# A change to a kernel

A Trainium2 kernel in Tile. Each change is traced through the code before it is run; then its result is given, and at the end why.

## The inputs

From the reference program:

~~~python
D_MODEL = 1024
BATCH = 1
SEQ = 1024
DEPTH = 1
DEC_BATCH = 1
DEC_SEQ = 32
PAST_LEN = 256
CHUNK = 64
N_HEADS = 8
HEAD_DIM = 64
SB_WIDTH = N_HEADS * HEAD_DIM
CONV_WIDTH = 512
CONV_K = 3
PLE_DIM = 256
D_FF = 4 * D_MODEL
Q_BLOCK = 128
EPS = 1e-6
SPLITS = tuple(int(s) for s in np.cumsum([SB_WIDTH, SB_WIDTH, SB_WIDTH, CONV_WIDTH, CONV_WIDTH, CONV_WIDTH, D_MODEL]))
N_PROJ = 3 * SB_WIDTH + 3 * CONV_WIDTH + 2 * D_MODEL
kernel_name = "stick_breaking_shortconv_griffin_step"
_drawn_inputs = setup_inputs
def setup_inputs(seed: int = 0) -> dict:
    key = jax.random.key(seed)
    ks = jax.random.split(key, 24)
    f32 = jnp.float32
    n = lambda k, shape, s: jax.random.normal(k, shape, f32) * s
    return {
        "x_prompt": n(ks[0], (BATCH, SEQ, D_MODEL), 1.0),
        "x_sample": n(ks[1], (DEC_BATCH, DEC_SEQ, D_MODEL), 1.0),
        "p_prompt": n(ks[2], (DEPTH, BATCH, SEQ, PLE_DIM), 1.0),
        "p_sample": n(ks[3], (DEPTH, DEC_BATCH, DEC_SEQ, PLE_DIM), 1.0),
        "cache_k": n(ks[4], (DEPTH, DEC_BATCH, PAST_LEN, N_HEADS, HEAD_DIM), 1.0),
        "cache_v": n(ks[5], (DEPTH, DEC_BATCH, PAST_LEN, N_HEADS, HEAD_DIM), 1.0),
        "cache_conv": n(ks[6], (DEPTH, DEC_BATCH, CONV_K - 1, CONV_WIDTH), 1.0),
        "g_mix": 1.0 + n(ks[7], (DEPTH, D_MODEL), 0.02),
        "w_in": n(ks[8], (DEPTH, D_MODEL, N_PROJ), D_MODEL ** -0.5),
        "conv_w": n(ks[9], (DEPTH, CONV_K, CONV_WIDTH), CONV_K ** -0.5),
        "w_attn_out": n(ks[10], (DEPTH, SB_WIDTH, D_MODEL), SB_WIDTH ** -0.5),
        "w_conv_out": n(ks[11], (DEPTH, CONV_WIDTH, D_MODEL), CONV_WIDTH ** -0.5),
        "w_o": n(ks[12], (DEPTH, D_MODEL, D_MODEL), D_MODEL ** -0.5),
        "g_ffn": 1.0 + n(ks[13], (DEPTH, D_MODEL), 0.02),
        "w_up": n(ks[14], (DEPTH, D_MODEL, D_FF), D_MODEL ** -0.5),
        "w_down": n(ks[15], (DEPTH, D_FF, D_MODEL), D_FF ** -0.5),
        "g_ple": 1.0 + n(ks[16], (DEPTH, D_MODEL), 0.02),
        "w_ple_gate": n(ks[17], (DEPTH, D_MODEL, D_MODEL), D_MODEL ** -0.5),
        "w_ple": n(ks[18], (DEPTH, PLE_DIM, D_MODEL), PLE_DIM ** -0.5),
        "g_final": 1.0 + n(ks[19], (D_MODEL,), 0.02),
    }
def setup_inputs(seed=0):
    import zlib
    import numpy as np
    out = dict(_drawn_inputs(seed))
    spreads = {}
    factors = {'g_ffn': 3.448, 'g_ple': 8.0, 'g_final': 2.839}
    for name, (base, spread) in spreads.items():
        noise = np.random.default_rng([zlib.crc32(name.encode()), seed]).standard_normal(out[name].shape)
        drawn = base * np.exp(spread * noise) if base else spread * noise
        out[name] = __import__('jax').numpy.asarray(drawn.astype(out[name].dtype))
    for name, factor in factors.items():
        out[name] = (out[name] * factor).astype(out[name].dtype)
    return out
~~~

## The kernel

This version passes the check below. Parts that the changes do not touch are left out, as marked.

~~~python
from contextlib import ExitStack
from functools import partial
import concourse.bass as bass
import concourse.tile as tile
from concourse import mybir
from concourse.masks import make_identity
from concourse._compat import with_exitstack
F32 = mybir.dt.float32
F32R = mybir.dt.float32r
AF = mybir.ActivationFunctionType
ALU = mybir.AluOpType
PSUM = bass.MemoryType.PSUM
P = 128
D = 1024
KD = D // P
SEQ = 1024
DEC = 32
T = SEQ + DEC
TT = T // 3
NTT = 3
PAST = 256
NH = 8
HD = 64
SB = 512
CW = 512
PLE = 256
DFF = 4096
NSET_ = DFF // (2 * P)
EPS = 1e-6
HALVES = ("B11", "B21", "B22", "T1", "T2", "T3", "T4")
NBUF = 34
RB = 4
# ... lines 33 to 41 stand in the diff
ORDER = "LSAFBFG"
START = 2.5
MM = {mybir.EngineType.Activation, mybir.EngineType.PE, mybir.EngineType.DVE, mybir.EngineType.Pool}
@with_exitstack
def tile_step(
    ctx: ExitStack,
    tc: tile.TileContext,
    xf, xr_, pT, ckT, cache_v, vecs,
    w_in, w_attn_out, w_conv_out, w_o, w_up, w_down, w_ple_gate, w_ple,
    y_main, y_last, k_out, v_out, v_sample, conv_out,
):
    nc = tc.nc
    cpool = ctx.enter_context(tc.tile_pool(name="cpool", bufs=1))
    bpool = ctx.enter_context(tc.tile_pool(name="bpool", bufs=NBUF))
    wraw = ctx.enter_context(tc.tile_pool(name="wraw", bufs=RB))
    wsp = ctx.enter_context(tc.tile_pool(name="wsp", bufs=2))
    dpool = ctx.enter_context(tc.tile_pool(name="dpool", bufs=1, space=bass.MemoryType.DRAM))
    def blk(name, dt=F32, shape=None):
        return bpool.tile(shape or [P, T], dt, tag="B", name=name)
    ts = [slice(t * TT, (t + 1) * TT) for t in range(NTT)]
    ident = cpool.tile([P, P], F32, name="ident")
    make_identity(nc, ident)
    ones = cpool.tile([P, P], F32, name="ones")
    nc.vector.memset(ones, 1.0)
    eps_t = cpool.tile([P, 1], F32, name="eps_t")
    nc.vector.memset(eps_t, EPS)
    keep = cpool.tile([P, DEC], F32, name="keep")
    drop = cpool.tile([P, DEC], F32, name="drop")
    for m_, a_, b_ in ((keep, 1.0, 0.0), (drop, 0.0, 1.0)):
        nc.gpsimd.memset(m_, a_)
        for p_ in range(4):
            r_ = m_[32 * p_ : 32 * p_ + 32, :]
            nc.gpsimd.affine_select(
                r_, r_, pattern=[[-1, DEC]], compare_op=ALU.is_gt, fill=b_, base=0, channel_multiplier=1
            )
    vecT = cpool.tile([P, 52], F32, name="vecT")
    nc.scalar.dma_start(vecT, vecs)
    gmix, gffn, gple, gfin = (vecT[:, 8 * j : 8 * j + 8] for j in range(4))
    cwT = vecT[:, 32:44]
    ccT = vecT[:, 44:52]
    def raw_w(w, n, kb, name):
        raw = wraw.tile([P, kb, P], F32, tag="raw", name=f"raw_{name}")
        nc.sync.dma_start(raw, w[n])
        return raw
    def load_w(w, n, kb, name, raw=None):
        if raw is None:
# ... lines 88 to 91 left out
        nc.vector.tensor_tensor(lo, raw, hi.bitcast(F32), op=ALU.subtract)
        return hi, lo
    def gemm(ps, w, c0, xh, xl, cols, order=None):
# ... lines 95 to 97 left out
            wh, wl = hi[:, k, c0 : c0 + P], lo[:, k, c0 : c0 + P]
            nc.tensor.matmul(ps, wh, xh[k][:, cols], start=(k == order[0]), stop=False)
            nc.tensor.matmul(ps, wh, xl[k][:, cols], start=False, stop=False)
            nc.tensor.matmul(ps, wl, xh[k][:, cols], start=False, stop=(k == order[-1]))
    def split(src, name):
        h = blk(f"{name}h", F32R)
        l = blk(f"{name}l", F32R)
        nc.scalar.copy(h, src)
        nc.vector.tensor_tensor(l, src, h.bitcast(F32), op=ALU.subtract)
        return h, l
    TH = T // 2
    TQ = TH // 2
    halves = [slice(0, TH), slice(TH, T)]
    quarters = [slice(t * TQ, (t + 1) * TQ) for t in range(4)]
    oper = {k: [None] * 4 for k in ("B11", "B12", "B21", "B22", "T1", "T2", "T3", "T4")}
    add, sub = ALU.add, ALU.subtract
    dve, pool = nc.vector.tensor_tensor, nc.gpsimd.tensor_tensor
    raws, ws, side = {}, {}, []
    wpool, pools, turn = [None], [], [0]
    spare_ps = []
    def group(name, n=TT):
        if spare_ps:
            return spare_ps.pop(0)[:, :n]
        p_ = pools[turn[0] % len(pools)]
        turn[0] += 1
        return p_.tile([P, 384], F32, tag="g", name=name)[:, :n]
    def operand(k, j):
        oper[k][j] = d = blk(f"{k}_{j}", F32R, [P, 2, TH])
        return d
    def mix(out, a, g, b, op):
        nc.vector.scalar_tensor_tensor(out, a, g, b, op0=ALU.mult, op1=op)
    def part_t(k, j, src):
        d = operand(k, j)
        nc.scalar.copy(d[:, 0, :], src)
        dve(d[:, 1, :], src, d[:, 0, :].bitcast(F32), op=sub)
    def half_w(src, name):
        h = wpool[0].tile([P, 4, P], F32R, tag="sh", name=f"sh{name}", bufs=SHB)
        nc.scalar.copy(h, src)
        l = wpool[0].tile([P, 4, P], F32R, tag="sl", name=f"sl{name}", bufs=SHB)
        dve(l, src, h.bitcast(F32), op=sub)
        return h, l
    def even_odd(w):
        return [tuple(x[:, i::2, :] for x in w) for i in range(2)]
    def fetch_pair(s_, w, n):
        raws[s_] = [raw_w(w, i, KD, f"{s_}_{i - n}") for i in (n, n + 1)]
# ... lines 143 to 151 stand in the diff
            w.update(zip(("A11", "A12"), even_odd(load_w(None, 0, KD, f"{s_}", raw=r1))))
# ... lines 153 to 162 stand in the diff
            if g is not first or s_ not in held_p:
                steps.setdefault(n, []).append(g)
        for n in range(max(at) + 1):
            for f in steps.get(n, ()):
                f()
            yield
    held_p, c11 = {}, {}
    early_raw, early_w = {}, {}
    def early_fetch(s_, w, n):
        early_raw[s_] = raw_w(w, n, KD, f"e{s_}")
    def early_split(s_):
        early_w[s_] = even_odd(load_w(None, 0, KD, f"e{s_}", raw=early_raw.pop(s_)))
    def early_first(s_, t):
        p_ = early_ps[s_, t] = products(f"e{s_}_{t}", ((early_w[s_][0], "B11"),), quarters[t])
        nc.scalar.copy(held_p[s_][:, quarters[t]], p_)
    def early_second(s_, t):
        p_ = early_ps.pop((s_, t))
        products("", ((early_w[s_][1], "B21"),), quarters[t], p_)
        return p_
    early_ps = {}
    def products(name, terms, c, p_=None, ks=range(4), first=None, last=True):
        new = p_ is None if first is None else first
        if p_ is None:
            p_ = group(f"ps_{name}", TQ)
        n = 0
        for (wh, wl), b in terms:
            for k in ks:
                o, z = oper[b][k], last and n == len(ks) * len(terms) - 1
                on = dict(skip_group_check=not (new and last))
                nc.tensor.matmul(p_, wh[:, k, :], o[:, 0, c], start=new and n == 0, stop=False, **on)
                nc.tensor.matmul(p_, wh[:, k, :], o[:, 1, c], start=False, stop=False, **on)
                nc.tensor.matmul(p_, wl[:, k, :], o[:, 0, c], start=False, stop=z, **on)
                n += 1
        return p_
    def seven(s_, m1, m2, last, after=None):
        after = after or {}
        w = ws.pop(s_)
        u2, s5 = ([wpool[0].tile([P, TQ], F32, tag=k, name=f"{k}_{s_}{t}") for t in range(2)] for k in ("u2", "s5"))
        q = [(t, quarters[t], quarters[2 + t]) for t in range(2)]
        x, z = [None] * 2, [None] * 2
        def product(a, b, t, on=None):
            return products(f"{a}{s_}_{t}", ((w[a], b),), quarters[t], on)
        def done(k):
            after.get(k, int)()
        if s_ in held_p:
# ... lines 208 to 212 left out
            for t, a, b in q:
                x[t] = product("S2", "T2", t)
                nc.scalar.copy(u2[t], x[t])
                dve(s5[t], s5[t], p1[t], op=sub)
                yield
        else:
# ... lines 219 to 231 left out
            for t, a, b in q:
                dve(m1[:, a], product("A12", "B21", t), p1[t], op=add)
                yield
            done("11")
        for t, a, b in q:
            product("S3", "T3", t, x[t])
            if s_ in held_p:
                dve(u2[t], u2[t], p1[t], op=add)
            dve(m2[:, b], x[t], s5[t], op=sub)
            yield
        done("22")
        for t, a, b in q:
            product("S4", "B22", t, z[t])
            dve(m1[:, b], u2[t], z[t], op=sub)
            yield
        done("12")
        for t, a, b in q:
            product("A22", "T4", t, x[t])
            if s_ in held_p:
                dve(m2[:, a], x[t], p1[t], op=add)
                last(m2, a)
            else:
                last(m2, a, x[t])
            yield
            if t == 0:
                done("near")
        held_p.pop(s_, None)
        done("21")
    def after(n, *gens):
        for _ in range(n):
            yield
        for g in gens:
            yield from g
    def call(f, *a):
        f(*a)
        yield
    def run(body):
        for _ in body:
            for g in list(side):
                if next(g, g) is g:
                    side.remove(g)
# ... lines 273 to 309 left out
    def parts_x(h, c, fs=(0, 2, 4, 6, 1, 3, 5, 7)):
        for f in fs:
# ... lines 312 to 316 left out
            mix(d[:, 1, c], src, g, d[:, 0, c].bitcast(F32), sub)
    def sums_x():
        x = [dict(x11=xw[0][j][:, 0, :], x21=xw[0][j][:, 1, :], x12=xw[1][j][:, 0, :], x22=xw[1][j][:, 1, :]) for j in range(4)]
        g = [(gmix[:, 2 * j : 2 * j + 1], gmix[:, 2 * j + 1 : 2 * j + 2]) for j in range(4)]
        def scaled_t3(j):
            nc.scalar.activation(x[j]["x12"], x[j]["x12"], AF.Copy, scale=g[j][0])
            mix(x[j]["x22"], x[j]["x22"], g[j][1], x[j]["x12"], sub)
        def t1(j):
            mix(x[j]["x12"], x[j]["x11"], g[j][0], x[j]["x12"], sub)
        def t2(j):
            mix(x[j]["x11"], x[j]["x11"], g[j][0], x[j]["x22"], add)
        def t4(j):
            mix(x[j]["x21"], x[j]["x21"], g[j][1], x[j]["x11"], sub)
# ... lines 330 to 335 left out
        near, far = (0, 1), (2, 3)
        each(scaled_t3, near)
# ... lines 338 to 341 left out
        for k in ("T1", "T3"):
            parts(k, near)
            yield
            parts(k, far)
            yield
        each(t2)
        yield
        yield
        parts("T2", near)
        each(t4, near)
        yield
        parts("T2", far)
        each(t4, far)
        for i in range(3):
            load_rows(i)
        yield
        parts("T4", near)
        yield
        parts("T4", far)
    def spread(r9, dst, q0):
        w = min(3 * P, T - q0 * P)
        pr = tps.tile([P, 512], F32, tag="tp", name="pr")
        for i in range(q0, q0 + 3):
            n = P if i < 8 else DEC
            dg = cpool.tile([P, P], F32, tag="dg", name="dg", bufs=3)
            nc.vector.tensor_scalar(dg, ident, r9[:, i : i + 1], None, op0=ALU.mult)
            nc.tensor.matmul(pr[:, (i - q0) * P : (i - q0) * P + n], ones, dg[:, :n], start=True, stop=True)
        if dst is not None:
            nc.scalar.copy(dst[:, q0 * P : q0 * P + w], pr[:, :w])
        return pr[:, :w]
    def stats_x():
        nc.vector.memset(ssq, 1.0)
        for i in range(9):
            n = P if i < 8 else DEC
            r = rows[i % 3][:n, :]
            nc.scalar.activation(r, r, AF.Square, accum_out=ssq[:n, i : i + 1])
            if i < 6:
                load_rows(i + 3)
            for _ in range(3 if i in (2, 5) else 1):
                yield
        nc.scalar.activation(rst, ssq, AF.Sqrt, bias=eps_t, scale=1.0 / D)
        nc.vector.reciprocal(rst, rst)
        for _ in range(3):
            yield
        for q0 in (0, 3, 6):
            spread(rst, rs, q0)
    gd = dpool.tile([16, P, T], F32, name="gd")
    NSET = DFF // (2 * P)
    NCH = 2
    NP_ = NSET // NCH
# ... lines 392 to 397 stand in the diff
    qd = dpool.tile([4, P, 2, SEQ], F32, name="qd")
    kd = dpool.tile([4, 2, P, SEQ], F32, name="kd")
    vd = dpool.tile([4, 2, P, 8 * P], F32, name="vd")
    cvd = dpool.tile([4, 2, P, T], F32, name="cvd")
    ed = dpool.tile([KD, P, T], F32, name="ed")
    oT = []
    ch, cl = [], []
    st, cst = {}, {}
    qsT, ksT, vsT = ([cpool.tile(sh, F32, name=f"{nm}s{p}") for p in range(4)] for nm, sh in (("q", [P, DEC]), ("k", [P, DEC]), ("v", [P, P])))
    for p_ in range(4):
        nc.gpsimd.memset(vsT[p_], 0.0)
    vlast = cpool.tile([64, 4, 2, 4], F32, name="vlast")
    def feed(units):
        got = {}
        def fetch(upto):
            for i in range(len(units)):
                if i <= upto and i not in got:
                    got[i] = units[i][0]()
        fetch(1)
        w = units[0][1](got[0])
        yield
        for i, (_, _, body, (at, ahead), then) in enumerate(units):
            it, n, last = body(w), 0, i + 1 == len(units)
            while True:
                if n == at:
                    fetch(i + ahead)
                if n == then and not last:
                    w = units[i + 1][1](got[i + 1])
                size = next(it, it)
                if size is it:
                    break
                n += 1
                yield size
    def scaled(m, by=None):
        if by is None:
            dve(m, m, rs, op=ALU.mult)
        else:
            nc.vector.scalar_tensor_tensor(m, m, by, rs, op0=ALU.mult, op1=ALU.mult)
    def keys_or_queries(nm, p, m):
        scaled(m, HD**-0.5 if nm == "q" else None)
        yield
        yield
        d = [qd[p, :, i, :] if nm == "q" else kd[p, i] for i in range(2)]
        h = blk(f"{nm}h{p}", F32R, [P, SEQ])
        nc.scalar.copy(h, m[:, :SEQ])
        nc.scalar.copy((qsT if nm == "q" else ksT)[p], m[:, SEQ:])
        nc.sync.dma_start(d[0], h.bitcast(F32))
        if nm == "k":
            nc.sync.dma_start(k_out[p], m)
            for _ in range(4):
# ... lines 448 to 450 left out
        dve(l.bitcast(F32R), l, h.bitcast(F32), op=sub)
        nc.sync.dma_start(d[1], l)
        yield
    def values(p, m):
        scaled(m)
        for _ in range(3):
# ... lines 457 to 460 left out
        dve(dv[:, 1:], m[:, : SEQ - 1], m[:, 1:SEQ], op=sub)
# ... lines 462 to 470 left out
        for q0 in (0, 4):
            pt = tps.tile([P, 4, P], F32, tag="tp", name=f"pt_v{p}_{q0}")
            for i in range(4):
                nc.tensor.transpose(pt[:, i, :], dv[:, (q0 + i) * P : (q0 + i + 1) * P], ident)
            for j in range(2):
                h, src = vs[j][:, q0 : q0 + 4, 0:64], pt[:, :, 64 * j : 64 * j + 64]
                nc.scalar.copy(h, src)
                dve(vs[j][:, q0 : q0 + 4, 64:128], src, h.bitcast(F32), op=sub)
# ... lines 479 to 481 left out
    def conv_in(nb, m):
# ... lines 483 to 488 left out
        nc.sync.dma_start(conv_out[nb, 1], u[:, T - 2 :])
# ... lines 490 to 498 left out
        mix(y[:, 1:], u[:, : T - 1], w1, y[:, 1:], add)
        nc.vector.tensor_scalar(s, e[:, 0:2], w0, None, op0=ALU.mult)
        mix(s, e[:, 1:3], w1, s, add)
        yield
        mix(y[:, 2:], u[:, : T - 2], w0, y[:, 2:], add)
        mix(y[:, SEQ : SEQ + 2], e[:, 2:4], w2, s, add)
        yield
    def conv_gate(nb, m):
# ... lines 507 to 509 left out
        for _ in range(3):
# ... lines 511 to 515 left out
        dve(m.bitcast(F32R), m, h.bitcast(F32), op=sub)
# ... lines 517 to 525 left out
    def follow(nm, n, ms, wait=0):
        gens = []
        for p, m in zip((n, n + 1), ms):
# ... lines 529 to 532 left out
            elif nm == "cc":
                cst["cc", p] = m
                gens.append(call(scaled, m))
            else:
                gens.append({"cx": conv_in, "cb": conv_gate, "g": gate_done}[nm](p, m))
        side.extend([after(wait, gens[0]), after(wait + {"v": 6, "cx": 8, "cb": 7, "g": 3}.get(nm, 1), gens[1])])
    def first_gates():
# ... lines 540 to 548 left out
        for n, (s_, i, t) in enumerate(order):
# ... lines 550 to 564 left out
            if n == 4:
                side.append(sums_x())
            elif n in (6, 7):
                prepare_plain("i1", n - 6)
            elif n == 8:
                fetch_in(2)
                side.append(prepare("i2"))
# ... lines 572 to 574 left out
    def second_parts(a):
# ... lines 576 to 578 left out
        for _ in range(4):
            yield
        for i in range(2):
# ... lines 582 to 584 left out
            mix(d[:, 1, :], r[:, i, :], g, d[:, 0, :].bitcast(F32), sub)
# ... lines 586 to 588 left out
    def gate_group(n, w, sg, t):
        ps, q = group(f"ps_g{n}_{t}", TQ), quarters[t % 2]
# ... lines 591 to 608 left out
    def put(gen, size, count):
        plan.extend([(size, partial(next, gen, None))] * count)
# ... lines 611 to 620 left out
    def plan_gates(ns):
        for n in ns[:-2]:
            i = len(plan)
            hook(i - 32, partial(gate_fetch, n))
            hook(i - 12, partial(gate_split, n))
            for t in range(4):
                put(gate_pieces(n, t), 0.25, 4)
            hook(len(plan), partial(gate_store, n))
        i = len(plan)
        for n in ns[-2:]:
            hook(i - 32, partial(gate_fetch, n))
        hook(i - 12, partial(gate_split, ns[-2]))
        hook(i + 2, partial(gate_split, ns[-1]))
        for c in range(2):
            for j, n in enumerate(ns[-2:]):
                for t in (2 * c, 2 * c + 1):
                    put(gate_pieces(n, t), 0.25, 4)
                    if c:
                        hook(len(plan), partial(p_split, 2 * j + t - 2), partial(conv_part, 2 * j + t - 2))
                if c:
                    hook(len(plan), partial(gate_store, n))
# ... lines 642 to 648 left out
    def p_split(i):
# ... lines 650 to 654 left out
        dve(pl[f][:, c], praw[f][:, c], ph[f][:, c].bitcast(F32), op=sub)
    ew = {}
    def embed_fetch(g):
        raw = ew[g] = wraw.tile([P, 8, P], F32, tag="raw", name=f"raw_pw{g}")
# ... lines 659 to 682 left out
    live = {}
# ... lines 684 to 705 left out
        live[p, j, i] = r, L
# ... lines 707 to 722 left out
    def flip(p, j, i):
        nm = f"{p}{j}{i}"
        r, _ = live.pop((p, j, i))
        c, u = i // 2, i % 2
        if u == 0:
            live["A"] = [[None, None], [None, None]]
            for s_ in range(2):
# ... lines 730 to 732 left out
                for hl in range(2):
                    if nblk == 4:
                        a = blk(f"at{nm}{hl}{s_}", F32R, [P, 4, 256])
                    else:
                        a = apool.tile([P, 2, 256], F32R, tag="A2", name=f"at{nm}{hl}{s_}", bufs=2)
# ... lines 738 to 756 left out
    def gather(p, j, c):
# ... lines 758 to 775 left out
        pending.append(partial(nc.vector.scalar_tensor_tensor, out, av[0:64, :], end, lo, op0=add, op1=add))
# ... lines 777 to 780 left out
    def conv_part(i):
        for j, to in enumerate((ch, cl)):
# ... lines 783 to 785 left out
    full = [slice(0, T)]
# ... lines 787 to 799 left out
    def branch_low(b):
        nm, n = b
        lo = wsp.tile([P, 4, P], F32R, tag="wlo", name=f"wlo_o{nm}{n}")
        dve(lo, fetched[b][0], made[b].bitcast(F32), op=sub)
# ... lines 804 to 815 left out
    def branch_group(b, t):
# ... lines 817 to 819 left out
        made[b, t] = ps = group(f"ps_o{nm}{n}_{t}")
# ... lines 821 to 824 left out
    def merge_add(n, c):
        dve(mg[n][:, c], mg[n][:, c], fetched["a", n][1][:, c], op=add)
# ... lines 827 to 831 left out
    def merge_low(n, c):
        dve(ml[n][:, c], mg[n][:, c], mh[n][:, c].bitcast(F32), op=sub)
# ... lines 834 to 839 left out
    def conv_low(n):
        w = cw[n]
        dve(w[:, 1], fetched["c", n][0], w[:, 0].bitcast(F32), op=sub)
# ... lines 843 to 845 left out
    def conv_pieces(n):
        w = cw.pop(n)
        for c in ts:
            ps = group(f"ps_oc{n}_{c.start}")
# ... lines 850 to 856 left out
    def plan_rest():
# ... lines 858 to 861 left out
        hook(i0 - 40, partial(embed_fetch, 0), partial(embed_fetch, 1))
        hook(i0 - 6, partial(embed_split, 0))
        hook(i0 + 2, partial(embed_split, 1))
        while ne < e_ or nc_ < c_:
# ... lines 866 to 868 left out
            else:
                n = nc_ // 12
                if nc_ % 12 == 0:
                    i = len(plan)
                    hook(i - 28, partial(branch_fetch, ("c", n)))
                    hook(i - 9, partial(conv_high, n))
                    hook(i - 7, partial(conv_low, n))
                    hook(i - 5, partial(conv_gates, n))
                put(cs[n][1], 0.165, 1)
                nc_ += 1
    SEQ_B = [("c", CFILL)]
# ... lines 880 to 889 left out
    def branches():
        seq = SEQ_B
        for i, b in enumerate(seq):
            prev, nxt = seq[i - 1] if i else None, seq[i + 1] if i + 1 < len(seq) else None
            if i + 2 < len(seq):
                branch_fetch(seq[i + 2])
            else:
                wo_fetch(i + 2 - len(seq))
# ... lines 898 to 943 left out
    total = sum(size for size, _ in plan)
# ... lines 945 to 965 left out
    with tc.manual_schedule(engines=MM):
        nc.scalar.preload_act_table_set("sqrt_and_others")
        run(first_gates())
        for s_ in range(2, len(SETS)):
            nm, n = SETS[s_]
            if s_ == 2:
                side.append(after(1, stats_x()))
            elif s_ == 4:
                nc.scalar.preload_act_table_set("sigmoid_and_others")
            if s_ + 1 < len(SETS):
                side.append(prepare(f"i{s_ + 1}", AT_IN))
            else:
                side.extend([after(4, second_parts(0)), after(6, second_parts(1)), after(4, call(hooks_to, -20)), after(10, call(hooks_to, 0))])
            if s_ + 2 < len(SETS):
                side.append(after(5, call(fetch_in, s_ + 2)))
            m = blk(f"m1_i{s_}"), blk(f"m2_i{s_}")
            run(seven(f"i{s_}", *m, copy_of))
# ... lines 983 to 989 left out
        while side:
# ... lines 991 to 1000 left out
    def samples():
# ... lines 1002 to 1008 left out
        s, r = blk("ss", F32, [P, 2, LK]), blk("sr", F32, [P, 2, LK])
# ... lines 1010 to 1019 left out
        for j in range(2):
            pt = turned([P, 4, P], f"pas{j}")
            for a, (s0, n) in enumerate(((0, P), (P, P), (PAST, DEC))):
                nc.tensor.transpose(pt[:n, a, :], s[:, j, s0 : s0 + n], ident)
            at = blk(f"ats{j}", F32, [P, 3, P])
            nc.gpsimd.memset(at[:, 2, :], 0.0)
            nc.scalar.copy(at[:, 0:2, :], pt[:, 0:2, :])
            nc.scalar.copy(at[:DEC, 2, :], pt[:DEC, 2, :])
            ats.append(at)
# ... lines 1029 to 1045 left out
    splits = {}
    for p in range(3):
        for i in range(4):
            splits.setdefault(LAST - 21 + 4 * p + i, []).append((p, slice(264 * i, 264 * i + 264)))
    def spare(n):
        scan, turn, held, new = blocks_at(n - 1), blocks_at(n - 2), blocks_at(n - 3), blocks_at(n)
# ... lines 1052 to 1055 left out
        u += 0.42 * len(splits.get(n - 1, ()))
        return u / 2.93
    def shares():
        base = [spare(n) + 0.25 * (n < 2) for n in range(LAST + 2)]
        lo, hi = -2.0, 2.0
        for _ in range(50):
# ... lines 1062 to 1072 left out
    def split_high(p, c):
# ... lines 1074 to 1077 left out
        split_low.append(partial(dve, ol[p][:, c], oT[p][:, c], oh[p][:, c].bitcast(F32), op=sub))
    with tc.manual_schedule(engines=MM):
        queries(0, 0, 0)
        queries(0, 0, 1)
        for i, m in enumerate(last_m[1]):
            nc.sync.dma_start(gd[last_m[0] + i], m)
        for n in range(LAST + 3):
# ... lines 1085 to 1089 left out
            if n < LAST:
                i = steps[n][2]
                if i % 2 == 0 and n + 4 < LAST:
                    p_, j_, i_ = steps[n + 4]
                    queries(p_, j_, i_ // 2)
                if i == 2 and n + 8 < LAST:
                    keys_values(*steps[n + 8][:2])
            for op in ORDER:
# ... lines 1098 to 1109 left out
                elif op == "F" and n < LAST + 2:
                    done_f += 1
                    fill(share[n] + (share[n + 1] - share[n]) * done_f / nf)
                    if done_f == 1 and n in SAMPLE_AT:
                        next(sample, None)
                elif op == "G" and n >= 3 and steps[n - 3][2] % 2 == 1:
                    p, j, i_ = steps[n - 3]
                    gather(p, j, i_ // 2)
                elif op in "AB" and 2 <= n <= LAST + 1:
                    if op == "A":
                        parts = flip(*steps[n - 2])
                    next(parts, None)
            for p, c in splits.get(n, ()):
# ... lines 1123 to 1130 left out
        split_high(3, slice(768, T))
# ... lines 1132 to 1135 left out
    fpool = wpool[0] = c_mlp.enter_context(tc.tile_pool(name="fpool", bufs=2))
    pools[:] = [gps, gps2, gps2]
    turn[0] = 0
    def row_rms(src, r9, blocks, name, square=False):
        ps = tps.tile([P, 512], F32, tag="tp", name=f"ps_{name}")
        for i in blocks:
            m = P if i < 8 else DEC
            nc.tensor.matmul(ps[:m, i : i + 1], src[:, i * P : i * P + m], ones[:, 0:1], start=True, stop=True)
        b0, b1 = blocks[0], min(8, blocks[-1] + 1)
        for m, a, b in ((P, b0, b1), (DEC, 8, blocks[-1] + 1)):
            if a >= b:
                continue
            if square:
                nc.vector.tensor_scalar(r9[:m, a:b], ps[:m, a:b], 1.0 / D, EPS, op0=ALU.mult, op1=ALU.add)
# ... lines 1150 to 1159 left out
    ssq1 = blk("ssq1")
# ... lines 1161 to 1169 left out
    def sums(j, e, o):
# ... lines 1171 to 1176 left out
        mix(t2, x22, go, t1, ALU.add)
# ... lines 1178 to 1181 left out
    def fetch_t(j, pair):
# ... lines 1183 to 1186 left out
        raw_t[j].update({f"T{2 * pair + i + 1}": t_[:, i, :] for i in range(2)})
    def part_raw(k, j):
        part_t(k, j, raw_t[j][k])
    def fetch_up(s_):
# ... lines 1191 to 1202 left out
    def wo_low(n):
        raw, hi = wo[n]
        lo = wsp.tile([P, KD, P], F32R, tag="wlo", name=f"wlo_wo{n}")
        dve(lo, raw, hi.bitcast(F32), op=sub)
        wo[n] = hi, lo
    def wo_group(n, t, ks, ps=None):
        if ps is None:
            ps = wo[n, t] = group(f"ps_wo{n}_{t}")
# ... lines 1211 to 1215 left out
    def wo_post(n, t):
        dve(xs[n][:, ts[t]], wo.pop((n, t)), xs[n][:, ts[t]], op=add)
    def wo_after(n):
        x1.append(xs[n])
        nc.sync.dma_start(xd[n], xs[n])
        operands(n)
        q = ssq1 if n == 0 else blk(f"sq{n}")
        nc.scalar.square(q, xs[n])
        if n:
            (dve if n == KD - 1 else pool)(ssq1, ssq1, q, op=add)
    def wo_sums(n):
        if n % 2 and n < KD - 1:
            for k, src in sums(n // 2, x1[n - 1], x1[n]).items():
                nc.sync.dma_start(td["T1 T2 T3 T4".split().index(k)][n // 2], src)
    def output_projection():
        for n in range(KD):
            if n + 2 < KD:
                wo_fetch(n + 2)
            else:
                early_up(n + 2 - KD)
            if n + 1 < KD:
                wo_high(n + 1)
            else:
                early_split("u0")
            if n == 0:
                branch_post(("a", KD - 1), 2)
                for t in range(NTT):
                    wo_group(0, t, range(KD - 1))
                merge_add(KD - 1, ts[2])
                merge_high(KD - 1, ts[2])
                merge_low(KD - 1, ts[2])
                wo_low(1)
                for t in range(NTT):
                    wo_group(0, t, [KD - 1], wo[0, t])
                    wo_post(0, t)
                continue
            wo_group(n, 0, range(KD))
            if n > 1:
                wo_post(n - 1, 2)
            if n + 1 < KD:
                wo_low(n + 1)
            wo_after(n - 1)
            wo_group(n, 1, range(KD))
            wo_post(n, 0)
            wo_sums(n - 1)
# ... lines 1261 to 1273 stand in the diff
        for i in range(0, T, 132):
            nc.vector.reciprocal(rs2[:, i : i + 132], rs2[:, i : i + 132])
            yield
    bh, bl = [None] * KD, [None] * KD
    def relu2(m, c, src=None):
        nc.scalar.activation(m[:, c], m[:, c] if src is None else src, AF.Relu)
    def square(m, c):
        nc.scalar.square(m[:, c], m[:, c])
    def mid_sums(s_, m1, m2):
        a, b = halves
        ta, tb = blk(f"ta{s_}", F32, [P, 2, TH]), blk(f"tb{s_}", F32, [P, 2, TH])
        dve(ta[:, 0, :], m1[:, a], m1[:, b], op=sub)
        nc.sync.dma_start(md("T1", s_), ta[:, 0, :])
        dve(m1[:, b], m2[:, b], m1[:, b], op=sub)
        nc.sync.dma_start(md("T3", s_), m1[:, b])
        dve(ta[:, 1, :], m1[:, b], m1[:, a], op=add)
        nc.sync.dma_start(md("T2", s_), ta[:, 1, :])
        yield
        dve(tb[:, 0, :], m2[:, a], ta[:, 1, :], op=sub)
# ... lines 1293 to 1299 stand in the diff
                if i % 2 == 0:
                    pair, out = (blk(f"{c}{i}", F32, [P, 2, TH]) for c in ("pe", "ce"))
                held_p[s_], c11[i] = pair[:, i % 2, :], out[:, i % 2, :]
            for t in range(2):
                if k == "P":
                    early_first(s_, t)
# ... lines 1306 to 1312 stand in the diff
                nc.scalar.square(c11[i], c11[i])
                nc.sync.dma_start(md("B11", i), c11.pop(i))
    def up_set(s_):
        m1, m2 = blk(f"m1_{s_}"), blk(f"m2_{s_}")
        if s_ < NEARLY:
            nc.sync.dma_start(m1[:, halves[0]], md("B11", s_))
        sums_ = mid_sums(s_, m1, m2)
        def done(m, i, c, key):
            square(m, halves[c])
            nc.sync.dma_start(md(key, s_), m[:, halves[c]])
        def c11():
            relu2(m1, halves[0])
            done(m1, 0, 0, "B11")
        def c22():
            relu2(m2, halves[1])
            done(m2, 1, 1, "B22")
        def c12():
            relu2(m1, halves[1])
# ... lines 1331 to 1338 stand in the diff
    )
    ND = NCH * 7 * 4
    dws, opd, mraw, sw, dt_ = {}, {}, {}, {}, {}
    def unit(u):
        c, r = divmod(u, 28)
        i, n2 = divmod(r, 4)
        return c, i, n2
    def quarter_w(to, a, b, c, n2):
        n = 2 * n2 + a
        nc.sync.dma_start(to, w_down[n, b][:, c * NP_ : (c + 1) * NP_, :])
    def fetch_w(u):
        c, i, n2 = unit(u)
        k = SEVEN[i][0]
        raw = dws[u] = wraw.tile([P, NP_, P], F32, tag="raw", name=f"raw_dn{u}")
        a, b = {"P2": (0, 1), "P5": (1, 1), "P4": (1, 1), "P3": (0, 1)}.get(k, (0, 0))
        quarter_w(raw, a, b, c, n2)
        if k == "P5":
            sw[n2] = swp.tile([P, T], F32, tag="sw", name=f"sw{u}")
            quarter_w(sw[n2][:, : NP_ * P].rearrange("p (k n) -> p k n", n=P), 1, 0, c, n2)
        elif k == "P7":
            dws[u] = raw, wraw.tile([P, NP_, P], F32, tag="raw", name=f"raw_dn{u}b")
            quarter_w(dws[u][1], 1, 0, c, n2)
    def sum_w(u):
        c, i, n2 = unit(u)
        k, raw = SEVEN[i][0], dws[u]
        if k in ("P1", "P4", "P2"):
            return
        s = sw[n2][:, : NP_ * P].rearrange("p (k n) -> p k n", n=P)
        if k == "P7":
            dve(raw[0], raw[0], raw[1], op=sub)
            dws[u] = raw[0]
        elif k == "P3":
            dve(raw, s, raw, op=sub)
        else:
            dve(s, s, raw, op=add if k == "P5" else sub)
            dws[u] = s
    def high_w(u):
        hi = wsp.tile([P, NP_, P], F32R, tag="whi", name=f"whi_dn{u}")
        nc.scalar.copy(hi, dws[u])
        dws[u] = dws[u], hi
    def low_w(u):
        raw, hi = dws[u]
        lo = wsp.tile([P, NP_, P], F32R, tag="wlo", name=f"wlo_dn{u}")
        dve(lo, raw, hi.bitcast(F32), op=sub)
        dws[u] = hi, lo
    def fetch_mid(v):
# ... lines 1385 to 1394 left out
    def low_mid(v):
        l = blk(f"fl{v}", F32R, [P, 2, TH])
        dve(l, mraw.pop(v), opd[v].bitcast(F32), op=sub)
# ... lines 1398 to 1406 left out
    def settle(n=1):
        for _ in range(min(n, len(later))):
# ... lines 1409 to 1418 left out
    def into_x(c, n, h, src, e):
        (dve if c == NCH - 1 else pool)(src, src, rs2[:, halves[h]], op=ALU.mult)
        def whole():
            dve(e, e, src, op=add)
            if c < NCH - 1:
                nc.sync.dma_start(xe[n][:, halves[h]], e)
            else:
                q = dp.tile([P, TH], F32, tag="q", name=f"q{n}{h}", bufs=2)
                nc.scalar.square(q, e)
                later.insert(0, partial(squares, n, h, q))
        later.append(whole)
    seen = {}
    def squares(n, h, q):
        if not seen:
            seen["ssq2"] = blk("ssq2")
        s2 = seen["ssq2"][:, halves[h]]
        if h in seen:
            dve(s2, s2, q, op=add)
        else:
            nc.vector.tensor_copy(s2, q)
        seen[h] = True
    def norm_late(n, c):
# ... lines 1441 to 1445 left out
        mix(bl[n][:, c], x_, g, bh[n][:, c].bitcast(F32), sub)
    def down_unit(u):
# ... lines 1448 to 1452 left out
        ends = {"P2": (0, 0), "P7": (1, 1), "P4": (1, 0), "P3": (0, 1)}.get(k)
        if ends:
            n, h = 2 * n2 + ends[0], ends[1]
# ... lines 1456 to 1462 left out
        for t in range(2):
            ps = group(f"ps_dn{u}_{t}", TQ)
# ... lines 1465 to 1472 left out
            elif k in ("P2", "P6"):
                dve(d[:, q], ps, held("b1", n2)[:, q], op=add)
            elif k == "P7":
                b6 = held("b6", n2)[:, q]
                dve(d[:, q], ps, held("b5", n2)[:, q], op=add)
                dve(b6, ps, b6, op=add)
            elif k == "P4":
                dve(d[:, q], ps, d[:, q], op=add)
            else:
                dve(d[:, q], d[:, q], ps, op=sub)
            yield
        if k == "P6":
            b5 = held("b5", n2)
            later.append(partial(dve, b5, d, b5, op=sub))
        if ends:
            into_x(c, n, h, d, e)
    tt = [slice(0, 384), slice(384, 768), slice(768, T)]
    PASSES = ((0, 1, 2, 3, 4, 5, 6, 7), (6, 7, 0, 1, 2, 3, 4, 5), (4, 5, 1, 2, 3, 0, 6, 7))
    todo = [(t, n) for t, ns in enumerate(PASSES) for n in ns]
# ... lines 1492 to 1498 left out
    LW = T - 2 * 3 * P
# ... lines 1500 to 1514 left out
    def ple_low(i):
        hi, lo = pws[SPLITS[i][1]]
        dve(lo, praws.pop(i), hi.bitcast(F32), op=sub)
    def embedding(u):
        if u < len(todo):
            t, n = todo[u]
            e = ems[u] = swp.tile([P, T], F32, tag="sw", name=f"em{u}")
# ... lines 1522 to 1534 left out
    def post_b(u):
# ... lines 1536 to 1538 left out
        pool(xx, xx, g, op=add)
    def post_c(u, by=pool):
# ... lines 1541 to 1544 left out
        else:
            q = tile_g(f"pq{u}", t)
            nc.scalar.square(q, xx)
            by(ssq, ssq, q, op=add)
# ... lines 1549 to 1559 left out
    def everywhere(dst, q0):
        w = min(3 * P, T - q0 * P)
        pr = tps.tile([P, 512], F32, tag="tp", name="pr")
        for i, dg in zip(range(q0, q0 + 3), seen["dg"]):
            n = P if i < 8 else DEC
            nc.tensor.matmul(pr[:, (i - q0) * P : (i - q0) * P + n], ones, dg[:, :n], start=True, stop=True)
        nc.scalar.copy(dst[:, q0 * P : q0 * P + w], pr[:, :w])
    def rows_into(ps, src, first, last):
        for i in range(3):
            nc.tensor.matmul(
                ps[:LB, i : i + 1], src[:, i * LB : (i + 1) * LB], ones[:, 0:1], start=first and i == 0, stop=last and i == 2,
                skip_group_check=True,
            )
    def last_rows(ps):
# ... lines 1574 to 1577 left out
        for i in range(3):
# ... lines 1579 to 1583 left out
            nc.tensor.matmul(pr[:, i * LB : (i + 1) * LB], ones[:LB, :], dg[:LB, :LB], start=True, stop=True)
        return pr
    def busy(n):
        ps = tps.tile([P, 512], F32, tag="tp", name="ps_busy")
        for _ in range(n):
            nc.tensor.matmul(ps[:, :P], ones, ones, start=True, stop=True)
    def finish(u):
# ... lines 1591 to 1599 left out
        dve(xx, xx, g_, op=add)
        q = tile_g("ql", 2)
        dve(q, xx, xx, op=ALU.mult)
        ps = tps.tile([P, 512], F32, tag="tp", name="ps_last")
# ... lines 1604 to 1613 left out
        tiles = {}
        for n0, bs in ((0, (1, 2, 3)), (4, POOL_Y), (3, (0, 6, 7))):
            tiles[n0] = y = blk(f"yl{n0}", F32, [P, 3, LW])
            for j, i in enumerate(bs):
# ... lines 1618 to 1620 left out
                elif i < KD - 1:
                    dve(o, xi, pr, op=ALU.mult)
                else:
                    nc.vector.scalar_tensor_tensor(o, xi, gfin[:, i : i + 1], pr, op0=ALU.mult, op1=ALU.mult)
        nc.sync.dma_start(y_last[:, 0:3, :], tiles[0])
        nc.sync.dma_start(y_last[:, 3:5, :], tiles[4][:, :2, :])
        nc.scalar.dma_start(y_last[:, 5:7, :], tiles[3][:, :2, :])
        nc.sync.dma_start(y_last[:, 7:8, :], tiles[3][:, 2:, :])
    def ple_step(u, split, more=(), turn_=None):
        embedding(u + 1)
        if split is not None:
            ple_fetch(split + 2)
            ple_high(split)
        gate_of(u)
        if turn_:
            diagonals(*turn_)
        posts = POSTS.get(u, (u - 1,))
        if u < 3:
            posts = ()
        for v in posts:
            post_a(v)
        if split is not None:
            ple_low(split)
        for f in more:
            f()
        for v in posts:
            post_b(v)
        for v in CLOSE.get(u, (u - 2,) if u > 6 else ()):
            post_c(v)
    POSTS = {3: (0,), 4: (1, 2), 5: (3, 4), 6: (5,)}
    CLOSE = {4: (0,), 5: (1, 2), 6: (3, 4), 7: (5,)}
    with tc.manual_schedule(engines=MM):
        branches()
        output_projection()
    with tc.manual_schedule(engines=MM):
        def all_t():
            o, e = x1[-1], x1[-2]
            raw_t[KD // 2 - 1] = sums(KD // 2 - 1, e, o)
            yield
            for i, k in enumerate(("T1", "T2", "T3", "T4")):
                for j in (3, 0, 1, 2):
                    part_raw(k, j)
                    if i == 1 and j < 3:
                        fetch_t(j, 1)
                    yield
        for j in range(KD // 2 - 1):
# ... lines 1667 to 1681 stand in the diff
                side.append(after(8, call(fetch_mids, 4, 6), call(high_w, 0), call(low_w, 0), call(fetch_w, 2)))
            run(up_set(s_))
        while side:
            run(range(1))
        c_mlp.close()
        swp = ctx.enter_context(tc.tile_pool(name="swp", bufs=4))
        c_down = ExitStack()
        dp = c_down.enter_context(tc.tile_pool(name="dp", bufs=1))
        x1 += [None] * KD
        LASTP = ND - 4
        for u in range(ND):
            v = u + 4
            if u + 1 < ND:
                high_w(u + 1)
            else:
                ple_high(0)
            if v < ND:
                high_mid(v)
            if u + 2 < ND:
                sum_w(u + 2)
            if u + 1 < ND:
                low_w(u + 1)
            else:
                ple_low(0)
            body = down_unit(u)
            if u + 3 < ND:
                fetch_w(u + 3)
            else:
                ple_fetch(u + 3 - ND)
            if v + 2 < ND:
                fetch_mid(v + 2)
            if u in (LASTP - 14, LASTP - 12):
                later.append(partial(norm_late, (u - LASTP + 14), halves[0]))
            elif u == LASTP:
                nc.scalar.preload_act_table_set("sqrt_and_others")
                later.extend(partial(norm_late, n, halves[0]) for n in (1, 3, 5, 7, 4))
                seen["rs3"], seen["ssq3"] = blk("rs3"), blk("ssq3")
            settle(1 + (u >= LASTP) + (u >= LASTP + 2))
            next(body)
            if v < ND:
                low_mid(v)
            settle(1 + (u >= LASTP))
            for _ in body:
                pass
        norm_late(6, halves[0])
        far = halves[1]
# ... lines 1728 to 1733 left out
        ple_step(0, 1, (partial(settle, 2),))
        row_rms(seen["ssq2"], r9, range(3), "n2a")
        ple_step(1, 2, (partial(settle, 9), partial(norm_late, 1, far)), (r9, 0))
        everywhere(seen["rs3"], 0)
        ple_step(2, 3, (partial(norm_late, 3, far), partial(norm_late, 5, far)))
# ... lines 1739 to 1742 left out
        ple_step(3, 4, (partial(norm_late, 7, far), partial(norm_late, 0, far)))
        ple_step(4, 5, (partial(norm_late, 2, far),))
        ple_step(5, 6, (partial(norm_late, 4, far),))
        ple_step(6, 7, (partial(norm_late, 6, far),), (r9, 3))
# ... lines 1747 to 1752 left out
        for u in range(8, 24):
            more = []
            for i in {20: (4,), 21: (5,), 22: (1, 2), 23: (3,)}.get(u, ()):
                xi = x1[i][:, lr]
                more.append(partial(nc.scalar.activation, xi, xi, AF.Copy, scale=gfin[:, i : i + 1]))
            for _ in range(1 if u < 19 else 2):
# ... lines 1759 to 1765 left out
            elif u in (12, 19):
                everywhere(seen["rsf"], 3 * t)
                ys.extend(partial(put_y, n, t) for n in range(KD))
        finish(23)
def kernel(**inputs):
# ... lines 1771 to 1778 left out
    def by_feature(v):
        return v.reshape(-1, P).T
# ... lines 1781 to 1783 left out
    data = {
        "xf": x.T.reshape(KD, P, T),
        "xr_": x,
        "pT": p.T.reshape(2, P, T),
# ... lines 1788 to 1797 left out
    outs = {
        "y_main": (KD, P, 2 * 3 * P),
        "y_last": (P, KD, T - 2 * 3 * P),
        "k_out": (4, P, T),
# ... lines 1802 to 1818 left out
    y = _np.concatenate([o["y_main"].reshape(D, -1), o["y_last"].transpose(1, 0, 2)[[5, 0, 1, 2, 3, 4, 6, 7]].reshape(D, -1)], axis=1).T
    k = o["k_out"].reshape(SB, T).T
    v = o["v_out"].reshape(SB, SEQ).T
# ... lines 1822 to 1829 left out
~~~

## The check

Each version is built for the chip and then run in the instruction-level simulator with its race detector on. The run must end, and the outputs must be finite and agree with the reference within bounds. A version can fail by a data race, a semaphore race, a deadlock, NaN or inf, wrong values, a read of memory that it has not written, or a refusal by the build. The simulator fills memory that was never written with NaN and refuses most reads of bytes that still belong to an earlier tile. Tile gives a tile its slot at its first write; tiles of one tag take their slots in the order in which the code first writes them, while other ready work may be reordered; a deadlock over slots is found when the kernel is built. The race detector takes semaphore waits and drains, with what follows from them, as order. Queue order serves between TensorE's matmuls and transposes, except in the row-tile case below; on another engine it does not order a compute instruction's write after an earlier compute instruction's read, whatever the distance. It also counts as data races, when nothing orders them, two engines on one PSUM bank and 32-partition quadrant, reads included; two matmuls from different row tiles of one tiling mode into one bank and quadrant; and two Pool instructions in which different Q7 cores both read or both write the same 16 partitions, the cores being counted from each operand's start partition. A wait on an engine's compute instruction covers its earlier compute instructions. Most reads of SBUF or PSUM bytes last written under another tensor's name are refused, padding included.

## Change 1, to the kernel above

~~~diff
--- before.py
+++ after.py
@@ -33,9 +33,8 @@
 EB = 4
 POOL_Y = (4, 5)
 SHB = 4
-AT1 = (5, 4, 6, 8, 10, 12)
+AT1 = (10, 4, 6, 8, 12, 18)
 NEARLY = 4
-AT2 = (4, 6, 8, 10, 12, 15)
 AT_IN = (4, 8, 10, 12, 14, 18)
 READY = (8, 9, 10, 11, 12, 13)
 CFILL = 4
@@ -143,9 +142,10 @@
     def prepare_plain(s_, i):
         w = load_w(None, 0, KD, f"{s_}_{i}", raw=raws[s_][i])
         ws.setdefault(s_, {}).update(zip(("A21", "A22") if i else ("A11", "A12"), even_odd(w)))
-    def prepare(s_, at=(6, 8, 10, 12, 14, 18)):
+    def prepare(s_, at=(6, 8, 10, 12, 14, 18), by=None):
         r1, r2 = raws.pop(s_)
         a11, a12, a21, a22 = r1[:, 0::2, :], r1[:, 1::2, :], r2[:, 0::2, :], r2[:, 1::2, :]
+        by = by or pool
         s2, s3, s4 = (wpool[0].tile([P, 4, P], F32, tag="s", name=f"s{i}_{s_}", bufs=3) for i in (2, 3, 4))
         w = ws[s_] = {}
         def first():
@@ -153,10 +153,10 @@
         def part(k, src):
             w[k] = half_w(src, f"{k}_{s_}")
         steps = {
-            0: [partial(pool, s3, a11, a21, op=sub)],
-            1: [partial(pool, a21, a21, a22, op=add)],
-            2: [partial(pool, s2, a21, a11, op=sub)],
-            3: [partial(pool, s4, s2, a12, op=sub)],
+            0: [partial(by, s3, a11, a21, op=sub)],
+            1: [partial(by, a21, a21, a22, op=add)],
+            2: [partial(by, s2, a21, a11, op=sub)],
+            3: [partial(by, s4, s2, a12, op=sub)],
         }
         parts = [partial(part, k, x) for k, x in (("S1", a21), ("S2", s2), ("S3", s3), ("S4", s4), ("A22", a22))]
         for n, g in zip(at, [first] + parts):
@@ -392,6 +392,7 @@
     md_ = {(k, c): dpool.tile([NP_, P, T // 2], F32, name=f"md{k}{c}") for k in HALVES for c in range(NCH)}
     def md(k, s_):
         return md_[k, s_ // NP_][s_ % NP_]
+    sqd = dpool.tile([P, T], F32, name="sqd")
     xd = dpool.tile([KD, P, T], F32, name="xd")
     xe = dpool.tile([KD, P, T], F32, name="xe")
     td = [dpool.tile([KD // 2, P, T // 2], F32, name=f"td{k}") for k in range(4)]
@@ -1261,13 +1262,18 @@
             wo_group(n, 2, range(KD))
             wo_post(n, 1)
         wo_post(KD - 1, 2)
+        early_split("u1")
         wo_after(KD - 1)
     def mean_squares():
         nonlocal rs2
+        ss = blk("ssb")
+        nc.sync.dma_start(ss, sqd)
+        for _ in range(8):
+            yield
         rs2 = blk("rs2")
         for c in ts:
             ps = tps.tile([P, 512], F32, tag="tp", name=f"ps_ms{c.start}")[:, :TT]
-            nc.tensor.matmul(ps, ones, ssq1[:, c], start=True, stop=True)
+            nc.tensor.matmul(ps, ones, ss[:, c], start=True, stop=True)
             nc.vector.tensor_scalar(rs2[:, c], ps, 1.0 / D, EPS, op0=ALU.mult, op1=ALU.add)
             yield
             yield
@@ -1293,7 +1299,7 @@
         nc.sync.dma_start(md("T4", s_), tb[:, 0, :])
     def up_early():
         order = [("P", 0), ("P", 1), ("C", 0), ("C", 1), ("P", 2), ("C", 2), ("P", 3), ("C", 3)]
-        splits = {("P", 0): 1, ("C", 1): 2, ("P", 2): 3}
+        splits = {("C", 0): 2, ("C", 1): 3}
         for k, i in order:
             s_ = f"u{i}"
             if k == "P":
@@ -1306,7 +1312,7 @@
                 else:
                     p_ = early_second(s_, t)
                     relu2(c11[i], quarters[t], p_)
-                if t == 0 and (k, i) in splits:
+                if t == 1 and (k, i) in splits:
                     early_split(f"u{splits[k, i]}")
                 yield
             if k == "C":
@@ -1331,8 +1337,15 @@
             square(m1, halves[1])
         def c21():
             done(m2, 1, 0, "B21")
-            next(sums_, None)
-        return seven(f"u{s_}", m1, m2, relu2, {"11": c11, "22": c22, "12": c12, "near": partial(next, sums_), "21": c21})
+            if s_ < NEARLY:
+                next(sums_)
+                side.append(after(1, sums_))
+            else:
+                next(sums_, None)
+        ends = {"11": c11, "22": c22, "12": c12, "21": c21}
+        if s_ >= NEARLY:
+            ends["near"] = partial(next, sums_)
+        return seven(f"u{s_}", m1, m2, relu2, ends)
     SEVEN = (
         ("P1", "A11", "B11"), ("P2", "A12", "B21"), ("P5", "S1", "T1"), ("P6", "S2", "T2"),
         ("P7", "S3", "T3"), ("P4", "A22", "T4"), ("P3", "S4", "B22"),
@@ -1667,15 +1680,17 @@
             fetch_t(j, 0)
         early_up(2)
         early_up(3)
-        side += [all_t(), after(1, call(fetch_up, 0)), after(3, prepare("u0", AT1)), after(7, call(fetch_up, 1))]
+        seq = [4, 0, 5, 1, 6, 2, 7, 3] + list(range(8, NSET))
+        side += [all_t(), after(1, call(fetch_up, seq[0])), after(3, prepare(f"u{seq[0]}", AT1, dve)), after(7, call(fetch_up, seq[1]))]
         run(up_early())
         x1.clear()
-        side.append(after(14, mean_squares()))
-        for s_ in range(NSET):
-            if s_ + 1 < NSET:
-                side.append(prepare(f"u{s_ + 1}", AT2) if s_ + 1 < NEARLY else prepare(f"u{s_ + 1}"))
-            if s_ + 2 < NSET:
-                side.append(after(5, call(fetch_up, s_ + 2)))
+        nc.sync.dma_start(sqd, ssq1)
+        side.append(after(120, mean_squares()))
+        for i_, s_ in enumerate(seq):
+            if i_ + 1 < NSET:
+                side.append(prepare(f"u{seq[i_ + 1]}", by=dve if seq[i_ + 1] < NEARLY else None))
+            if i_ + 2 < NSET:
+                side.append(after(5, call(fetch_up, seq[i_ + 2])))
             if s_ == NSET - 1:
                 side.append(after(1, call(fetch_w, 0), call(fetch_mids, 0, 4), call(fetch_w, 1)))
                 side.extend(after(5 + 2 * v, call(high_mid, v), call(low_mid, v)) for v in range(4))
~~~

### Trace

1. Hunks in order.
 - Constants: AT1 becomes (10,4,6,8,12,18) and AT2 goes. SHB stays 4.
 - `prepare` gains `by`, which picks Pool or DVE for s3, a21, s2 and s4 (tag "s", bufs=3). Its default step tuple is unchanged.
 - A DRAM tile `sqd` [P,T] is added.
 - `early_split("u1")` moves to the end of `output_projection` (tags whi, wlo, bufs=2).
 - `mean_squares` reads a block `ss` loaded from `sqd`.
 - `up_early` makes its splits at ("C",0) and ("C",1), at t==1.
 - `up_set` moves the last part of the mid sums of sets 0..3 into `side`.
 - The driver runs seq = [4,0,5,1,6,2,7,3,8..15], and preparations of sets 0..3 use DVE.

2. Do whi/wlo hold for the early splits? The first-write order is wo6, wo7, u0, u1. u0 takes wo6's slot. u1 is split after `wo_group(7, 2, ...)`, so wo7's readers precede it. u2 is split after `early_second("u0", 1)` has been issued, and u3 after `early_second("u1", 1)`. `early_first` of u2 and u3 comes later. Closed by `if t == 1 and (k, i) in splits`.

3. Raw slots (RB=4): early u0 and u1 are already split; u2 and u3 hold two slots; the u4 pair takes the other two. `after(7, call(fetch_up, seq[1]))` acts at side trip 8. `up_early` yields twice per entry, so split u2 precedes trip 6 and split u3 precedes trip 8. The u0 pair finds its slots.

4. First preparation, u4 with AT1: n=0 is at trip 4. S1 falls at trip 8, S2 at 10, S3 at 12, `first` at 14, S4 at 16. `first` needs u2's whi slot, whose last reader is ("C",2), t=1, at trip 12. A22 at n=18 is trip 22, which is trip 6 of u4's `seven`. All three "s" tiles of u4 are consumed by trip 16. No conflict here.

5. Trip lengths of `seven`. The plain branch has seven products of two trips, 14. The held branch (sets 0..3) has S1, S2, S3, S4 and A22, two trips each, 10. The S1 loop of the held branch is in left-out lines; five lines there fit a p1 list and one loop of t with one yield. The lines seen give eight trips besides it. `run` advances each member of `side` once per trip, in list order, so a preparation appended before the run does n=k at trip k+1.

6. sh/sl slots (4 each) over u4 to u0. u4's A22 at trip 6 follows the S1 products at 3 and 4. u0's S1 at trip 9 follows S2 at 5 and 6. u0's S2 at 11 follows S3 at 9 and 10. u0's S3 at 13 follows S4 at 11 and 12. u0's S4 at trip 1 of u0 follows u4's A22 product. This rotation is sound, and u0's parts are all made before their products (S4 at 1 before 7, A22 at 5 before 9).

7. "s" slots over u4 to u0: u4 has released all three, so the DVE writes of u0 at u4's trips 1, 3 and 4 get slots. u0 reads s2 at trip 11, s3 at 13, and s4 at u0's trip 1.

8. u0's run, 10 trips, prepares u5 with `by=None`, hence Pool. n=0 writes s3 at trip 1; u0's S2 and S3 parts are done, so slots are free. s2 is written at trip 3, s4 at trip 4. `first` is at trip 7 and S1 at trip 9. n=9 is trip 10. Remaining for u5: S2 at n=10, S3 at n=12, S4 at n=14, A22 at n=18.

9. u5's run prepares u1 with `by=dve`, since 1 < NEARLY. `side` holds u5's preparation ahead of u1's. By hand:
 - trip 1: u5 n=10 is half_w of s2; then u1 n=0 writes s3(u1) on DVE, taking s2(u5)'s slot.
 - trip 2: u1 n=1 is a21 in place.
 - trip 3: u5 n=12 is half_w of s3; then u1 n=2 writes s2(u1), taking s3(u5)'s slot.
 - trip 4: u5 n=13 does nothing; u1 n=3 does `partial(by, s4, s2, a12, op=sub)` on DVE. The three slots are held by s3(u1), s2(u1) and s4(u5).
 - trip 5: u5 n=14 is half_w of s4(u5): a copy on ACT, then `dve(l, src, h.bitcast(F32), op=sub)`.

10. Can s4(u1) get a slot at trip 4? s4(u5)'s last reader is that `dve(l, src, ...)` at trip 5, later on the same DVE queue. The block is under `tc.manual_schedule(engines=MM)`, and MM includes DVE, so DVE keeps code order. DVE would have to run the later subtraction to release the slot that its earlier subtraction waits for. The Trainium skill, on TensorE, describes VectorE's queue as strict FIFO, so nothing overtakes. That is a cycle.

11. Would the same pattern in the old kernel have been harmless? There the write of the next s4 was on Pool. Pool could wait while DVE went on to the S4 part and freed the slot. Moving the writer to DVE removes that freedom. The old AT2 also put S4 at n=12, before the next preparation's n=3; the new call uses the default tuple, S4 at n=14, even after a 10-trip set.

12. How sensitive is this to the left-out loop? S4(u5) precedes s4(u1) only if the held branch has at least 11 trips. Products for both t in one loop with the visible style give two trips, thus 10. The same collision recurs for u2 (prepared in u6 after u1) and for u3 (prepared in u7 after u2).

13. Remaining places. `sqd` is written from ssq1 before `ss` reads it, both tracked tiles, and rs2 is formed after trip 128 or so of about 208, before the down units read it. `c21` calls `next(sums_)` once and then hands the generator to `side`, so m2 keeps a live reader. The bpool total of 34 cannot be formed from the printed lines.

14. The cycle in step 9 does not depend on timing. It would be met while slots are assigned at the build, before any data question. Forecast: a slot deadlock on tag "s" between u1's s4 write and u5's S4 split, both on DVE.

Verdict before the run: it deadlocks (chance of passing: 13 in 100).

### Result

The version deadlocked.

~~~text
DeadlockException: Deadlock detected!
Tile raw_u6_1_10315 (needed by I-10316, InstDMACopy from kernel.py::83) is waiting for a slot of tag 'raw' of pool 'wraw' (bufs=4); all of that tag's slots are held by raw_u1_0_10121, raw_u1_1_10123, raw_u5_1_9873, raw_u6_0_10313.
Tile s4_u1_10230 (needed by I-10282, InstTensorTensor from kernel.py::167) is waiting for a slot of tag 's' of pool 'fpool' (bufs=3); all of that tag's slots are held by s2_u1_10228, s3_u1_10229, s4_u5_10040.
If the tiles on a line above must be live at the same time, raise bufs= for their tag or give some of them another tag.
  line 1830, in kernel: with _tile.TileContext(nc) as tc:
~~~

## Trying a fix

Steps 9 and 10 found it: `s4_u1` finds the three `s` slots under `s2_u1`, `s3_u1` and `s4_u5`, the last read later on DVE. The `raw_u6_1` line follows from that stall. A repair can split S4 of u5, u6 and u7 before the next set's n=3.

~~~diff
--- before.py
+++ after.py
@@ -1689,5 +1689,6 @@
         for i_, s_ in enumerate(seq):
             if i_ + 1 < NSET:
-                side.append(prepare(f"u{seq[i_ + 1]}", by=dve if seq[i_ + 1] < NEARLY else None))
+                at = (6, 8, 10, 12, 13 if s_ < NEARLY else 14, 18)
+                side.append(prepare(f"u{seq[i_ + 1]}", at, by=dve if seq[i_ + 1] < NEARLY else None))
             if i_ + 2 < NSET:
                 side.append(after(5, call(fetch_up, seq[i_ + 2])))
~~~

After a 10-trip run, n=13 is trip 4 of u5, and u5's preparation stands before u1's in `side`, so S4 is split before `s4_u1` is written. The same holds for u6 and u7. The earlier S4 halves take the `sh` and `sl` slots of u0's A22, whose products have ended. What remains is the `bpool` total: 28 operands and two pairs leave four of 34 slots, tight for the delayed sums, though it seems to fit. Chance of passing: 76 in 100.

The patched version passed the check.

The pass confirms that splitting S4 one trip earlier lets the slots rotate, and that the block total the forecast called tight fits; the patched version was not run on a chip. The patch cures the fault, adds no wait by hand, and keeps the DVE preparations and the new set order. It gives up one trip of S4's delay, also for u8, whose Pool-written successor did not need it. The 10-trip run rests partly on left-out lines.

## Why change 1 failed

The deciding rule comes from `with tc.manual_schedule(engines=MM)`, with DVE in `MM`: the engine keeps the written order, so a write may not wait for a slot whose last read is written later on that engine. Before the change Pool wrote s4 and could wait while DVE went on to the split. For sets 1 to 3, `AT2` also put the S4 split at n=12, ahead of the next preparation's n=3. With the default tuple after a 10-trip run, and with the write on DVE, the same order closes the cycle.

On a chip. The build stops while the instructions are being ordered, so no program exists and nothing reaches a chip.

The trace in hindsight. Steps 9 and 10 decided it and hold: they name the three holders and put the releasing subtraction one trip behind the write. Step 12's threshold recounts: the split is at trip 15 of u5's preparation and the write at L+4, so the write comes first unless L is 11 or more. Steps 5, 6 and 12 rested on left-out loops of `seven`. The message narrows L: with fewer than 10 trips the S2 split of u5 would come after the write of s3(u1), which would then have stalled first, yet the message lists s3(u1) and s2(u1) as holders. The recurrence for u2 and u3 was not run by itself. The patched version keeps the `sqd` path and the deferred mid sums, which closes step 13's open bpool doubt for the check. The trace did not foresee the 'raw' wait.

To carry over. When temporary writes move from one engine to another that is held to written order and also reads those temporaries, list writes and last reads per tag across the boundary of successive preparations, and check that no read that frees a slot stands on that engine behind the write that reuses the slot, or waits for work that stands behind it.
